# A change to a kernel

A Trainium2 kernel in raw Bass. Each change is traced through the code before it is run; then its result is given, and at the end why.

## The inputs

From the reference program:

~~~python
D_MODEL = 1024
BATCH = 1
SEQ = 256
DEPTH = 2
DEC_BATCH = 8
DEC_SEQ = 8
PAST_LEN = 1024
PAGE_SIZE = 128
N_MIXERS = 2
N_SWA_LAYERS = (DEPTH + 1) // 2
N_GLA_LAYERS = DEPTH // 2
SWA_HEAD_DIM = 64
SWA_HEADS = D_MODEL // SWA_HEAD_DIM
SWA_KV_HEADS = SWA_HEADS // 4
SWA_GROUP = SWA_HEADS // SWA_KV_HEADS
WINDOW = 128
SWA_BLOCK = 128
ROPE_THETA = 10000.0
GLA_HEADS = 4
GLA_KEY_DIM = D_MODEL // 2
GLA_VAL_DIM = D_MODEL
GLA_DK = GLA_KEY_DIM // GLA_HEADS
GLA_DV = GLA_VAL_DIM // GLA_HEADS
GLA_GATE_RANK = 16
GLA_GATE_NORMALIZER = 16.0
GLA_CHUNK = 64
N_EXPERTS = 64
TOP_K = 8
N_GROUPS = 8
TOPK_GROUPS = 4
EXPERT_FF = D_MODEL // 4
SHARED_FF = EXPERT_FF
ROUTED_SCALE = 2.5
MOE_BLOCK = 128
NORM_EPS = 1e-6
kernel_name = "hybrid_swa_gla_moe_adaln_step"
_drawn_inputs = setup_inputs
def setup_inputs(seed: int = 0) -> dict:
    key = jax.random.key(seed)
    ks = iter(jax.random.split(key, 40))
    f32 = jnp.float32
    def nrm(shape, scale):
        return jax.random.normal(next(ks), shape, f32) * scale
    D = D_MODEL
    qkv_w = (SWA_HEADS + 2 * SWA_KV_HEADS) * SWA_HEAD_DIM
    gla_in = 2 * GLA_KEY_DIM + 2 * GLA_VAL_DIM
    return {
        "x_prompt": nrm((BATCH, SEQ, D), 1.0),
        "x_sample": nrm((DEC_BATCH, DEC_SEQ, D), 1.0),
        "c_prompt": nrm((BATCH, D), 1.0),
        "c_sample": nrm((DEC_BATCH, D), 1.0),
        "cache_swa_k": nrm((N_SWA_LAYERS, DEC_BATCH, WINDOW, SWA_KV_HEADS, SWA_HEAD_DIM), 1.0),
        "cache_swa_v": nrm((N_SWA_LAYERS, DEC_BATCH, WINDOW, SWA_KV_HEADS, SWA_HEAD_DIM), 1.0),
        "state_gla": nrm((N_GLA_LAYERS, DEC_BATCH, GLA_HEADS, GLA_DK, GLA_DV), 0.5),
        "norm_mix_g": 1.0 + nrm((DEPTH, D), 0.05),
        "norm_ffn_g": 1.0 + nrm((DEPTH, D), 0.05),
        "final_g": 1.0 + nrm((D,), 0.05),
        "ada_w": nrm((DEPTH, D, 6 * D), 0.5 * D ** -0.5),
        "ada_b": nrm((DEPTH, 6 * D), 0.02),
        "swa_wqkv": nrm((N_SWA_LAYERS, D, qkv_w), D ** -0.5),
        "swa_sinks": nrm((N_SWA_LAYERS, SWA_HEADS), 0.5),
        "swa_wo": nrm((N_SWA_LAYERS, SWA_HEADS * SWA_HEAD_DIM, D), (SWA_HEADS * SWA_HEAD_DIM) ** -0.5),
        "gla_win": nrm((N_GLA_LAYERS, D, gla_in), D ** -0.5),
        "gla_wa1": nrm((N_GLA_LAYERS, D, GLA_GATE_RANK), D ** -0.5),
        "gla_wa2": nrm((N_GLA_LAYERS, GLA_GATE_RANK, GLA_KEY_DIM), GLA_GATE_RANK ** -0.5),
        "gla_ba": nrm((N_GLA_LAYERS, GLA_KEY_DIM), 0.1),
        "gla_norm_g": 1.0 + nrm((N_GLA_LAYERS, GLA_DV), 0.05),
        "gla_wo": nrm((N_GLA_LAYERS, GLA_VAL_DIM, D), GLA_VAL_DIM ** -0.5),
        "moe_router": nrm((DEPTH, D, N_EXPERTS), D ** -0.5),
        "moe_bias": nrm((DEPTH, N_EXPERTS), 0.01),
        "moe_wg": nrm((DEPTH, N_EXPERTS, D, EXPERT_FF), D ** -0.5),
        "moe_wu": nrm((DEPTH, N_EXPERTS, D, EXPERT_FF), D ** -0.5),
        "moe_wd": nrm((DEPTH, N_EXPERTS, EXPERT_FF, D), EXPERT_FF ** -0.5),
        "shared_wg": nrm((DEPTH, D, SHARED_FF), D ** -0.5),
        "shared_wu": nrm((DEPTH, D, SHARED_FF), D ** -0.5),
        "shared_wd": nrm((DEPTH, SHARED_FF, D), SHARED_FF ** -0.5),
    }
def setup_inputs(seed=0):
    import zlib
    import numpy as np
    out = dict(_drawn_inputs(seed))
    spreads = {}
    factors = {'swa_sinks': 7.515}
    for name, (base, spread) in spreads.items():
        noise = np.random.default_rng([zlib.crc32(name.encode()), seed]).standard_normal(out[name].shape)
        drawn = base * np.exp(spread * noise) if base else spread * noise
        out[name] = __import__('jax').numpy.asarray(drawn.astype(out[name].dtype))
    for name, factor in factors.items():
        out[name] = (out[name] * factor).astype(out[name].dtype)
    return out
~~~

## The kernel

This version passes the check below. Parts that the changes do not touch are left out, as marked.

~~~python
from contextlib import ExitStack
import concourse.bass as bass
import numpy as np
from concourse import mybir
F32 = mybir.dt.float32
F32R = mybir.dt.float32r
BF16 = mybir.dt.bfloat16
I32 = mybir.dt.int32
ALU = mybir.AluOpType
ACT = mybir.ActivationFunctionType
AX = mybir.AxisListType
P = 128
D = 1024
KC = D // P
SEQ = 256
DB, DT = 8, 8
NS = DB * DT
# ... lines 18 to 24 left out
NE, FF = 64, 256
NGRP = 8
NGU, NDN, DN_EARLY = 6, 5, 5
DN_PLACE = (3, 4, 0, 1, 2)
NFIX = 2
EPS = 1e-6
BIG = 1000.0
# ... lines 32 to 44 left out
def pass_plan(l):
    n96, light = WIDE[l], len(LIGHT_AT)
    first64 = NFIX + n96
    first32 = NE - n96 - 2 * light
    fixed = [[(r, 64) for r in range(NFIX)]]
    last64 = first32 - light
    wide = [[(NFIX + i, 96), (NE - 1 - i, 32)] for i in range(n96)]
# ... lines 52 to 87 left out
CONSTS = dict(
    lead=dict(ident=128, ones=128, fold=32, eps=1),
    moe=dict(slot=128, token=448, part=9, ecol=1, keycol=1, keyrow=64, caprow=64),
    start=dict(upper=128, upper2=128),
    swa=dict(cos=96, sin=96, mask0=128, mask1=256, maskc=128, maskn=120),
    caps=dict(caprow1=64),
    gla=dict(tri=128, tri8=64, reset=320, rowsel=4),
)
def const_layout():
    at, out, ranges = 0, {}, {}
    for part, sizes in CONSTS.items():
        lo = at
        for k, n in sizes.items():
            out[k] = (at, n)
            at += n
        ranges[part] = (lo, at)
    return out, ranges, at
def const_table():
    lay, _, n = const_layout()
    c = np.zeros((P, n), np.float32)
    def put(name, a):
        a = np.asarray(a, np.float32).reshape(a.shape[0], -1)
        c[:a.shape[0], lay[name][0]:lay[name][0] + a.shape[1]] = a
    i, j = np.arange(P)[:, None], np.arange(P)[None, :]
    put("ident", i == j)
    put("ones", np.ones((P, P)))
    put("fold", i % 32 == np.arange(32)[None, :])
    put("eps", np.full((P, 1), EPS))
    put("upper", i < j)
    put("upper2", i[:64] < j % 64)
    put("slot", np.broadcast_to(np.arange(P) - BIG, (P, P)))
    free = -np.ones(NS)
    put("token", np.broadcast_to(np.concatenate([np.arange(SEQ), free, SEQ + np.arange(NS), free]), (P, 448)))
# ... lines 121 to 127 stand in the diff
        put(name, np.broadcast_to(np.array(room), (P, NE)))
    half = HD // 2
    inv = (np.float32(10000.0) ** (-np.arange(half, dtype=np.float32) / np.float32(half))).astype(np.float32)
    pos = np.zeros((3, P), np.float32)
    pos[0], pos[1] = np.arange(P), P + np.arange(P)
    pos[2, :NS] = 1024 + np.arange(NS) % DT
    ang = (pos[:, :, None] * inv[None, None, :]).astype(np.float32)
    put("cos", np.cos(ang).transpose(1, 0, 2))
    put("sin", np.sin(ang).transpose(1, 0, 2))
    put("mask0", np.where(j <= i, 0.0, NEG))
    s = np.arange(2 * P)[None, :]
    rel = i + P - s
    put("mask1", np.where((rel >= 0) & (rel <= WIN), 0.0, NEG))
    t = i % DT
    put("maskc", np.where(j >= t, 0.0, NEG))
    w = np.arange(120)[None, :] - 56
    put("maskn", np.where((w >= 0) & (w <= t), 0.0, NEG))
    put("tri", i <= j)
    a, b = np.arange(NS)[:, None], np.arange(NS)[None, :]
    put("tri8", (a // DT == b // DT) & (a <= b))
    tok = np.arange(T)
    put("reset", np.broadcast_to(np.where((tok == 0) | (tok == P) | ((tok >= SEQ) & (tok % DT == 0)), 0.0, 1.0), (P, T)))
    put("rowsel", a // DT % 4 == np.arange(4)[None, :])
    return c
def blocks(w):
    k, n = w.shape[0] // P, w.shape[1] // 512
    return w.reshape(k, P, n, 512).transpose(2, 1, 0, 3).reshape(n, P, k * 512)
def laid_out(x):
# ... lines 156 to 175 left out
    out["shared_up"] = np.stack([blocks(np.concatenate([g, u], 1))[0] for g, u in zip(f["shared_wg"], f["shared_wu"])])
# ... lines 177 to 184 left out
    up = [f[n].reshape(2, NE, P, KC * FF) for n in ("moe_wg", "moe_wu")]
    out["moe_up"], out["moe_wd"] = np.concatenate(up, 3), f["moe_wd"]
    return {k: np.ascontiguousarray(v, np.float32) for k, v in out.items()}
class Flag:
    def __init__(self, handle):
        self.h, self.n = handle, 0
    def up(self, ins, k=1):
# ... lines 192 to 194 left out
    def wait(self, eng, n=None):
# ... lines 196 to 198 left out
def decoder_step(nc, a, debug=None):
    with ExitStack() as ctx:
# ... lines 201 to 209 left out
        bank = [pair[i // 2][:, i % 2, :] for i in range(4)]
        ybank = ctx.enter_context(nc.psum_tensor("ybank", [P, 2, 512], F32))
# ... lines 212 to 229 left out
        def cc(name):
            at, n = lay[name]
            part = next(p for p, (lo, hi) in const_range.items() if lo <= at < hi)
            lo = const_range[part][0]
            return csts[part][:, at - lo:at - lo + n]
        def const_load(part, c):
# ... lines 236 to 239 left out
            def _(pool):
                aux_in.up(pool.dma_start(csts[part][:, :], a["consts"][:, lo:hi]), 16)
        ident, ones = cc("ident"), cc("ones")
# ... lines 243 to 249 left out
        def stream(slot, parts, used=None):
            @block.sync
            def _(sp):
                if last_item[slot]:
                    sp.wait_ge(*last_item[slot])
                for dst, src in parts(gu_ring[:, slot, :].rearrange("p (k n) -> p k n", n=512)):
                    slot_in[slot].up(sp.dma_start(dst, src), 16)
# ... lines 257 to 275 left out
        def squares(act, i):
            act.activation(spare[:, i:i + 1], cc("eps"), ACT.Sqrt)
# ... lines 278 to 291 left out
        def root(act, i, b):
# ... lines 293 to 295 left out
            act.activation(rstd[:, :], b[:, 0:T], ACT.Sqrt, scale=1.0 / (32 * D), bias=cc("eps")).then_inc(N["root_full"], 1)
            if i:
                act.activation(spare[:, 4 + i:5 + i], cc("eps"), ACT.Sigmoid if i % 2 else ACT.Exp)
# ... lines 299 to 302 left out
        def scaled_dve(dve, i, scale, shift):
# ... lines 304 to 311 left out
            dve.tensor_tensor(s, s, bc_t(shift[:, :, 1:NC_]), ALU.add).then_inc(N["hs_full"], 1)
# ... lines 313 to 322 left out
        def gated_add(dve, m, src, gate):
            dve.scalar_tensor_tensor(xT[:, m, 0:SEQ], src[:, 0:SEQ], gate[:, m, 0:1], xT[:, m, 0:SEQ], ALU.mult, ALU.add)
# ... lines 325 to 328 left out
            dve.tensor_tensor(xT[:, m, SEQ:T], xT[:, m, SEQ:T], part_, ALU.add).then_inc(N["x_full"], 1)
# ... lines 330 to 334 left out
        def out_projection(i, slots, src, gate, scale, shift, ready):
            b_sum, seen = bank[2], {}
            @block.tensor
            def _(pe):
                for m in range(KC):
# ... lines 340 to 348 left out
                    seen[m] = (who.h, who.up(last))
# ... lines 350 to 383 left out
        def ada_part(pe, n):
# ... lines 385 to 396 left out
            ada_used[n] = item_used.up(last)
# ... lines 398 to 402 left out
        def ada_fold(pe, n):
            if ends_group(n):
                g = group_of[n]
                pe.wait_ge(A["copied"], g + 1)
                for j in range(4):
                    last = pe.matmul(ada_bank(n)[:, 32 * j:32 * j + 32], asb[g % 2][:, j * P:(j + 1) * P], cc("fold"), start=True, stop=True)
                last.then_inc(A["folded"], 1)
        def ada_mod(dve, n):
# ... lines 411 to 415 left out
            step = rounds[1] - rounds[0]
            dve.wait_ge(A["folded"], g + 1)
            dve.tensor_tensor(mod[l][:, :, :].rearrange("p (x j) c -> p x j c", j=4)[:, r:r + step * (c - 1) + 1:step],
                              ada_bank(n)[:, 0:P].rearrange("p (j n) -> p j n", n=32)[:, :, 0:NC_ * c].rearrange("p j (x c) -> p x j c", c=NC_),
                              vt1[:, 48 * l:48 * l + 48].rearrange("p (x j) -> p x j", j=4)[:, r:r + step * (c - 1) + 1:step]
                              .unsqueeze(3).to_broadcast([P, c, 4, NC_]),
                              ALU.add).then_inc(A["mod_full"], 1)
            if g in gain_after:
# ... lines 424 to 426 left out
                dve.scalar_tensor_tensor(s, s, 1.0, vt2[:, row:row + hi - lo].unsqueeze(2).to_broadcast([P, hi - lo, NC_]),
                                         ALU.add, ALU.mult).then_inc(A["mod_full"], 1)
                dve.wait_ge(A["mod_full"], mod_at(n))
        qkv_last, attention_read, states_out = [], [], []
        def front():
# ... lines 432 to 435 left out
            with ExitStack() as c:
# ... lines 437 to 476 left out
                def _(pool):
# ... lines 478 to 483 left out
                    aux_in.up(pool.dma_start(csts["moe"][:, :], a["consts"][:, lo:hi]), 16)
                    aux_in.up(pool.dma_start(router[:, :, :].rearrange("p k n -> p (k n)"), a["router"][0]), 16)
                    aux_in.up(pool.dma_start(biasr[:, :, :].rearrange("p l e -> p (l e)"), a["moe_bias"]), 16)
# ... lines 487 to 502 left out
                    for dst, lo in ((a["swa_k_prompt"], 1024), (a["swa_v_prompt"], 1280)):
                        stored.up(pool.dma_start(dst[0, 0].rearrange("s h d -> s (h d)"), qkv[:, 1, lo:lo + 256]), 16)
                    for dst, lo in ((a["swa_k_sample"], 1024), (a["swa_v_sample"], 1280)):
                        for bq in range(DB):
                            stored.up(pool.dma_start(dst[0, bq, WIN - DT:WIN].rearrange("s h d -> s (h d)"),
                                                     qkv[DT * bq:DT * bq + DT, 2, lo:lo + 256]), 16)
                    for new, old in ((a["swa_k_sample"][0], cK), (a["swa_v_sample"][0], cV)):
                        stored.up(pool.dma_start(new[:, 0:WIN - DT].rearrange("b s h d -> b s (h d)"),
# ... lines 511 to 514 left out
                def _(pe):
# ... lines 516 to 539 left out
                    def project(g):
# ... lines 541 to 563 left out
                        if g >= 5:
                            qkv_last.append(item_used.up(last))
# ... lines 566 to 682 left out
                def _(act):
# ... lines 684 to 738 left out
                    act.activation(spare[:, 8:9], cc("eps"), ACT.Exp)
# ... lines 740 to 768 left out
                def _(dve):
                    dve.memset(condT[:, :, :], 0.0).then_inc(F["cond"], 1)
                    reciprocal_root(dve, 0)
                    for half, n in enumerate((2, 3)):
# ... lines 773 to 779 left out
                        last = dve.tensor_tensor(s_, s_, bc_t(mod[0][:, lo:hi, 1:NC_], 4), ALU.add)
# ... lines 781 to 783 left out
                    def rope(i, steps_=(0, 1, 2)):
# ... lines 785 to 794 left out
                        cos = cc("cos")[0:tn, 32 * t:32 * t + 32].unsqueeze(1).to_broadcast([tn, 20, 32])
                        sin = cc("sin")[0:tn, 32 * t:32 * t + 32].unsqueeze(1).to_broadcast([tn, 20, 32])
# ... lines 797 to 804 left out
                        dve.tensor_tensor(x2, r4[2][0:tn, :, :], r4[3][0:tn, :, :], ALU.add).then_inc(F["roped"], 1)
# ... lines 806 to 810 left out
                    dve.tensor_tensor(qkv[0:NS, 2, 1024:1536], qkv[0:NS, 2, 1024:1536], GROUP_BANK[4][0:NS, :], ALU.add).then_inc(F["half_added"], 1)
                    rope(1)
                    ada_mod(dve, 8)
                    dve.tensor_copy(upper_b[:, 0, :], cc("upper"))
                    dve.tensor_copy(upper_b[:, 1, :], cc("upper2"))
                    dve.tensor_copy(upper_b[:, 2, :], ones)
                    for i in range(U + 3):
                        if 2 <= i <= 4:
                            rope(2, (i - 2,))
                        if i < U:
# ... lines 821 to 825 left out
                            if kind == "prompt":
                                m = cc("mask1" if x else "mask0").unsqueeze(1).to_broadcast([P, 2, nk])
                                last = dve.scalar_tensor_tensor(s[:, :, 0:nk], bk[:, :, 0:nk], HD ** -0.5, m, ALU.mult, ALU.add)
                            else:
                                dve.scalar_tensor_tensor(s[:, 0, 0:P], bk[:, 0, 0:P], HD ** -0.5, cc("maskc"), ALU.mult, ALU.add)
                                last = dve.scalar_tensor_tensor(s[:, 0, P:P + NS], bk[:, 0, P:P + NS], HD ** -0.5,
                                                                cc("maskn")[:, 56 - DT * x:120 - DT * x], ALU.mult, ALU.add)
# ... lines 833 to 862 left out
        def gla():
            with ExitStack() as c:
# ... lines 865 to 910 left out
                def _(pool):
                    aux_in.up(pool.dma_start(wa[:, :], a["wa"]), 16)
                    lo, hi = const_range["caps"]
                    aux_in.up(pool.dma_start(cc("caprow"), a["consts"][:, lo:hi]), 16)
                    aux_in.up(pool.dma_start(router[:, :, :].rearrange("p k n -> p (k n)"), a["router"][1]), 16)
# ... lines 916 to 937 left out
                def token_major(pe, chunks, done):
# ... lines 939 to 941 left out
                    for g in range(5):
# ... lines 943 to 950 left out
                        else:
# ... lines 952 to 954 left out
                            item_used.up(last, 2)
                        yield
                @block.tensor
                def _(pe):
# ... lines 959 to 974 left out
                    for n in range(4):
# ... lines 976 to 980 left out
                        if n == 3:
                            item_used.up(last)
# ... lines 983 to 1171 left out
                def _(dve):
# ... lines 1173 to 1176 left out
                    for n in range(4):
                        q_p, q_s = qk[:, n, 0:SEQ], qk[:, n, SEQ:T].rearrange("p (b t) -> p b t", t=DT)
                        dve.scalar_tensor_tensor(q_p, q_bank[n][:, T:T + 1].to_broadcast([P, SEQ]), DK ** -0.5, q_p, ALU.mult, ALU.add)
                        last = dve.scalar_tensor_tensor(q_s, q_bank[n][:, T + 1:T + NC_].unsqueeze(2).to_broadcast([P, DB, DT]), DK ** -0.5, q_s,
                                                        ALU.mult, ALU.add)
# ... lines 1182 to 1191 left out
                    for h in range(GH):
                        dve.tensor_tensor_scan(b_[:, h, :], cc("reset"), g_[:, h, :], 0.0, ALU.mult, ALU.add).then_inc(G["b_full"], 1)
# ... lines 1194 to 1240 left out
                    tri = cc("tri")
# ... lines 1242 to 1253 left out
                    dve.tensor_tensor(ats[:, :, :], bank[6][0:NS, 0:GH * NS].rearrange("p (h t) -> p h t", h=GH),
                                      cc("tri8")[0:NS, :].unsqueeze(1).to_broadcast([NS, GH, NS]), ALU.mult).then_inc(G["samp_full"], 1)
                    def keys_by_row(i):
# ... lines 1257 to 1259 left out
                        dve.tensor_tensor(km2[0:NS, 512 * (i % 2):512 * (i % 2) + 512].rearrange("p (d n) -> p d n", d=4),
                                          bank[7][0:NS, h * P:(h + 1) * P].unsqueeze(1).to_broadcast([NS, 4, P]),
                                          cc("rowsel")[0:NS, 0:4].unsqueeze(2).to_broadcast([NS, 4, P]), ALU.mult)
# ... lines 1263 to 1273 left out
                    def state(n):
                        h, dd = n // 2, n % 2
                        dve.wait_ge(G["st_psum"], n + 1)
                        for x in range(2):
                            for d in range(2):
                                bq = 4 * x + 2 * dd + d
                                s = s0[h][:, bq, :]
                                last = dve.scalar_tensor_tensor(s, s, ebl[:, h, 1 + bq:2 + bq], st_bank(n, x)[:, DV * d:DV * d + DV], ALU.mult, ALU.add)
                        last.then_inc(G["st_full"], 1)
                    def sums(h):
                        dve.tensor_scalar(stt[:, 1, h, :], stt[:, 0, h, :], 1.0 / DV, EPS, ALU.mult, ALU.add).then_inc(G["scan_step"], 1)
                        dve.wait_ge(G["scan_step"], 5 + h)
                        dve.reciprocal(stt[:, 1, h, :], stt[:, 1, h, :]).then_inc(G["sum_full"], 1)
                    def prompt(u):
# ... lines 1288 to 1292 left out
                        else:
                            dve.scalar_tensor_tensor(sp_[:, h, :], sp_[:, h, :], ebl[:, h, 0:1], s, ALU.mult, ALU.add).then_inc(G["sp_full"], 1)
# ... lines 1295 to 1313 left out
                def _(pool):
# ... lines 1315 to 1321 left out
                    for h in range(GH):
                        pool.wait_ge(G["sp_full"], 5 + h)
                        stored.up(pool.dma_start(a["gla_state_prompt"][0, 0, h], sp_[:, h, :]), 16)
# ... lines 1325 to 1337 left out
        SEMS = ("r_psum", "r_sig", "tok_psum", "tok_hi", "tok_lo", "sh_psum", "sh_silu", "sh_h", "topk_full",
                "cnt_psum", "pw_full", "pw_psum", "pwT_full", "perm_full", "sort_psum", "order_full", "h_kept",
# ... lines 1340 to 1342 left out
        S = {n: sem(n) for n in SEMS}
# ... lines 1344 to 1369 left out
        def expert_stream(l, dn_ring):
            w_up, wd = a["moe_up"][l], a["moe_wd"][l]
            @block.sync
            def _(sp):
# ... lines 1374 to 1378 left out
                for r in range(NFIX):
                    d = dn_of[(l, r)][0]
                    sp.dma_start(dn_ring[:, DN_PLACE[d], :], wd[r].rearrange("(p f) n -> p (f n)", p=P)).then_inc(down_in[d].h, 16)
                for r in range(NFIX):
# ... lines 1383 to 1405 left out
                for i in range(NFIX, NGU):
# ... lines 1407 to 1409 left out
                up, down = NGU, DN_EARLY
                for p in range(NP):
                    for r, _ in PASSES[l][p]:
                        if up < NE:
                            load_up(LOAD_ORDER[l][up])
                            up += 1
# ... lines 1416 to 1423 left out
        def shared_stream(l):
            def gate_up(dst):
                return [(dst.rearrange("p k n -> p (k n)"), a["shared_up"][l])]
            shared_in[l] = stream_next(gate_up)
        W0, W1, W2 = bank[7], bank[0], bank[1]
        acc = {(0, 0): bank[4], (0, 1): bank[5], (1, 0): bank[2], (1, 1): bank[3],
               (2, 0): bank[6][0:NS, :], (2, 1): bank[6][NS:P, :]}
        def moe(l):
            with ExitStack() as c:
# ... lines 1433 to 1443 left out
                shw = item(sg_)
                shd = dn_ring[:, DN_PLACE[shd_d], :].rearrange("p (f n) -> p f n", f=2)
                def step(ins):
                    settled(nc.vector, ins)
                with ExitStack() as c1:
                    tok32 = [sb(f"tok32_{t}", [P, D], c=c1) for t in range(2)] + [hbuf[:, KC * T:KC * T + D]]
                    slc, mm = (sb(n, [P, 3, NE], c=c1) for n in ("slc", "mm"))
                    mb2 = sb("mb2", [P, 3, 2, NE], BF16, c=c1)
                    t8 = sb("t8", [P, 24, 8], c=c1)
                    gs, gm, m8 = (sb(n, [P, 3, 8], c=c1) for n in ("gs", "gm", "m8"))
                    gr = sb("gr", [P, 3, 8], c=c1)
                    sm = sb("sm", [P, 3, 2], c=c1)
                    sigT = sb("sigT", [P, 2, P], c=c1)
                    pw = sb("pw", [P, 3, 2, NE], c=c1)
                    pwT = sb("pwT", [P, 3, P], c=c1)
                    keyr, over, perm = (sb(n, [P, NE], c=c1) for n in ("keyr", "over", "perm"))
                    cols = sb("cols", [P, 8], c=c1)
                    ones_b = upper_b[:, 2, :]
                    asb[:] = [None, sb("asb_moe", [P, 512], c=c1)]
                    @block.gpsimd
                    def _(pool):
                        normed(pool, 2 * l + 1)
                        pool.dma_start(h_saved, hbuf[:, 0:KC * T]).then_inc(S["h_kept"], 16)
                        pool.wait_ge(S["order_full"], l + 1)
                        for t, (t0, tn) in enumerate(TILES):
                            pool.wait_ge(S["tok_hi"], 6 * l + 2 * t + 2)
                            if t == 2:
                                pool.wait_ge(S["tok_lo"], 3 * l + 2)
# ... lines 1472 to 1478 stand in the diff
                        for k in range(KC):
                            chunk_normed(pe, 2 * l + 1, k)
                            for t in range(2):
                                last = pe.matmul(logit[64 * t:64 * t + 64, 0:P], router[:, k, :], hT[:, k, P * t:P * t + P],
                                                 start=(k == 0), stop=(k == KC - 1))
                        last.then_inc(S["r_psum"], 1)
                        normed(pe, 2 * l + 1)
                        for k in range(KC):
                            last = pe.matmul(logit2, router[:, k, :], hT[:, k, SEQ:T], start=(k == 0), stop=(k == KC - 1))
                        last.then_inc(S["r_psum"], 1)
                        def token_rows(n):
                            t, k4 = n // 2, n % 2
                            b = (W0, W1)[n % 2]
                            t0, tn = TILES[t]
                            if n >= 2:
                                pe.wait_ge(S["tok_hi"], 6 * l + n - 1)
                            for j in range(4):
                                last = pe.transpose(b[0:tn, j * P:(j + 1) * P], hT[:, 4 * k4 + j, t0:t0 + tn], ident)
                            last.then_inc(S["tok_psum"], 1)
                        token_rows(0)
                        token_rows(1)
                        pe.wait_ge(S["r_sig"], 2 * l + 1)
                        pe.transpose(W2[:, 0:64], sigT[0:64, 0, :], ident[0:64, 0:64])
                        pe.transpose(R1, sigT[64:P, 0, :], ident[64:P, 64:P])
                        pe.wait_ge(S["r_sig"], 2 * l + 2)
                        pe.transpose(W2[:, 64:128], sigT[0:64, 1, :], ident[0:64, 0:64]).then_inc(S["r_psum"], 1)
                        def shared_up(f, u, ks):
                            for k in ks:
                                last = pe.matmul(bank[2 + 2 * f + u][:, 0:T], shw[:, k, FF * u + P * f:FF * u + P * f + P], hT[:, k, :],
                                                 start=(k == 0), stop=(k == KC - 1))
                            return last
                        slot_in[sg_].wait(pe, sg_n)
                        shared_up(0, 0, range(2))
                        for n in range(2, 6):
                            token_rows(n)
                            if n == 2:
                                for x in ada_pair(2 * l + 1):
                                    ada_fold(pe, x)
# ... lines 1517 to 1544 stand in the diff
                        last.then_inc(S["pw_psum"], 1)
                        shared_up(1, 0, range(KC))
                        pe.wait_ge(S["pwT_full"], l + 1)
                        for t in range(3):
                            for u in range(2):
                                last = pe.matmul((W2, W1)[u][:, 64 * t:64 * t + 64], pwT[64 * u:64 * u + 64, t, :],
                                                 perm[64 * u:64 * u + 64, :], start=True, stop=True)
                        last.then_inc(S["sort_psum"], 1)
                        pe.wait_ge(A["mod_full"], mod_at(19 + 4 * l))
                        shared_up(1, 1, range(KC)).then_inc(S["sh_psum"], 1)
                        item_used.up(pe.drain())
                    @block.scalar
                    def _(act):
                        act.wait_ge(S["r_psum"], 3 * l + 1)
                        act.activation(sigT[:, 0, :], logit[:, 0:P], ACT.Sigmoid).then_inc(S["r_sig"], 1)
                        act.wait_ge(S["r_psum"], 3 * l + 2)
                        act.activation(sigT[0:NE, 1, :].rearrange("p (u t) -> p u t", u=2), logit2.unsqueeze(1).to_broadcast([NE, 2, NS]),
                                       ACT.Sigmoid).then_inc(S["r_sig"], 1)
                        for x in ada_pair(2 * l + 1):
                            ada_copy(act, x)
                        for n, (t, k4) in enumerate((t, k4) for t in range(3) for k4 in range(2)):
                            b = (W0, W1)[n % 2]
                            tn = TILES[t][1]
                            hi = htok[:, t, 0, :] if t < 2 else htok2[0:NS, :]
                            src = b[0:tn, :].rearrange("p (a m) -> p m a", m=8)
                            act.wait_ge(S["tok_psum"], 6 * l + n + 1)
                            act.copy(tok32[t][0:tn, :].rearrange("p (m a) -> p m a", m=8)[:, :, 64 * k4:64 * k4 + 64], src)
                            act.copy(hi.rearrange("p (m a) -> p m a", m=8)[:, :, 64 * k4:64 * k4 + 64], src).then_inc(S["tok_hi"], 1)
                        act.wait_ge(S["sh_psum"], 2 * l + 1)
                        act.activation(ovh[:, 0, :], bank[2][:, 0:T], ACT.Silu).then_inc(S["sh_silu"], 1)
                        act.wait_ge(S["pw_psum"], l + 1)
                        act.copy(pwT[:, :, :], W1[:, 0:384].rearrange("p (t n) -> p t n", n=P)).then_inc(S["pwT_full"], 1)
                        act.copy(wpartS[:, :, 3:6, :], cc("part").rearrange("p (s u) -> p s u", u=3).unsqueeze(3).to_broadcast([P, 3, 3, NE]))
                        act.wait_ge(S["sort_psum"], 2 * l + 2)
                        act.copy(wovS[:, :, :], W1[:, 0:192].rearrange("p (t e) -> p t e", t=3)).then_inc(S["w_parts"], 1)
                        act.wait_ge(S["sh_psum"], 2 * l + 2)
                        act.activation(ovh[:, 1, :], bank[4][:, 0:T], ACT.Silu).then_inc(S["sh_silu"], 1)
                    @block.vector
                    def _(dve):
                        dve.wait_ge(S["r_psum"], 3 * l + 3)
                        dve.tensor_tensor(slc[:, 0:3:2, :], W2[:, 0:P].rearrange("p (t e) -> p t e", e=NE),
                                          biasr[:, l, :].unsqueeze(1).to_broadcast([P, 2, NE]), ALU.add)
                        step(dve.tensor_tensor(slc[:, 1, :], R1, biasr[:, l, :], ALU.add))
                        flat = slc[:, :, :].rearrange("p t e -> p (t e)")
                        for g in range(24):
                            last = dve.max(t8[:, g, :], flat[:, 8 * g:8 * g + 8])
                        step(last)
                        t8g = t8[:, :, :].rearrange("p (t g) n -> p t g n", t=3)
                        step(dve.tensor_tensor(gs[:, :, :], t8g[:, :, :, 0], t8g[:, :, :, 1], ALU.add))
                        for t in range(3):
                            last = dve.max(m8[:, t, :], gs[:, t, :])
                        step(last)
                        step(dve.memset(m8[:, :, 4:8], -NEG))
                        for t in range(3):
                            last = dve.match_replace(gr[:, t, :], m8[:, t, :], gs[:, t, :], 3 * NEG)
                        step(last)
                        step(dve.tensor_tensor(gm[:, :, :], gr[:, :, :], gs[:, :, :], ALU.is_equal))
                        sl4 = slc[:, :, :].rearrange("p t (g e) -> p t g e", e=8)
                        step(dve.scalar_tensor_tensor(sl4, gm[:, :, :].unsqueeze(3).to_broadcast([P, 3, 8, 8]), NEG, sl4, ALU.mult, ALU.add))
                        for t in range(3):
                            last = dve.max(m8[:, t, :], slc[:, t, :])
                        step(last)
                        for t in range(3):
                            last = dve.match_replace(mm[:, t, :], m8[:, t, :], slc[:, t, :], 3 * NEG)
                        step(last)
                        for u in range(2):
                            last = dve.tensor_tensor(mb2[:, :, u, :], mm[:, :, :], slc[:, :, :], ALU.not_equal)
# ... lines 1612 to 1620 stand in the diff
                        w_ = pw[:, :, 1, :]
                        dve.tensor_tensor(w_[:, 0:3:2, :], W2[:, 0:P].rearrange("p (t e) -> p t e", e=NE), mb2[:, 0:3:2, 0, :], ALU.mult)
                        step(dve.tensor_tensor(w_[:, 1, :], R1, mb2[:, 1, 0, :], ALU.mult))
                        dve.tensor_reduce(sm[:, :, 0], w_, AX.X, ALU.add)
                        dve.wait_ge(S["sort_psum"], 2 * l + 1)
                        dve.tensor_copy(order[0:1, :], W0[0:1, 384:448]).then_inc(S["order_full"], 1)
                        dve.wait_ge(S["order_full"], l + 1)
                        step(dve.reciprocal(sm[:, :, 1], sm[:, :, 0]))
                        dve.scalar_tensor_tensor(w_, w_, 2.5, sm[:, :, 1:2].to_broadcast([P, 3, NE]), ALU.mult, ALU.mult)
                        dve.wait_ge(S["cnt_psum"], 2 * l + 2)
                        dve.scalar_tensor_tensor(pw[:, :, 0, :], W1[:, 0:192].rearrange("p (t e) -> p t e", e=NE), -BIG, mb2[:, :, 0, :],
                                                 ALU.add, ALU.mult).then_inc(S["pw_full"], 1)
                        step(dve.tensor_tensor(over[0:1, :], W0[0:1, 448:512], cc("caprow")[0:1, :], ALU.subtract))
                        step(dve.tensor_reduce(cols[0:1, 3:4], over[0:1, :], AX.X, ALU.max))
                        dve.tensor_scalar(excess[0:1, 0:1], cols[0:1, 3:4], 0.0, None, ALU.max)
                        for x in ada_pair(2 * l + 1):
                            ada_mod(dve, x)
                        dve.wait_ge(S["sh_silu"], 2 * l + 1)
                        dve.tensor_tensor(ovh[:, 0, :], ovh[:, 0, :], bank[3][:, 0:T], ALU.mult).then_inc(S["sh_h"], 1)
                        dve.wait_ge(S["sort_psum"], 2 * l + 2)
                        pos_ = W2[:, 0:192].rearrange("p (t e) -> p t e", t=3)
                        step(dve.tensor_copy(posS[:, :, :], pos_))
                c2 = ExitStack()
                sel = sb("sel", [P, 3, 4 * max(PITCH)], F32R, c=c2)
                gt = sb("gt", [P, 448], F32R, c=c2)
                yhi, ylo = (sb(n, [P, 2, 512], F32R, c=c2) for n in ("yhi", "ylo"))
                hh = sb("hh", [P, FF], c=c2)
                free = router[:, :, :].rearrange("p k e -> p (k e)")
                sg, hTs = free[:, 0:FF], free[:, FF:2 * FF].rearrange("p (f s) -> p f s", s=P)
                selb = sb("selb", [P, 3, 4 * P], BF16, c=c2)
                wsl_all = sb("wsl", [P, 2, 2], c=c2)
                wsl = [wsl_all[:, i, :] for i in range(2)]
                wall = rstd[:, 0:96].rearrange("p (j n) -> p j n", j=4)
                dg = hbuf[:, 3 * D:3 * D + T]
                any_left, rest_pe, rest_act, rest_dve = rest(l, dn_ring, wovS, dg, ovh)
                xg = hbuf[:, :].rearrange("p (b u s) -> p b u s", b=4, s=P)
                def tokens_of(p, k):
                    q, j = BATCH_OF[p]
                    if q == 0:
                        return xg[:, j, k, :]
                    if q % 2:
                        return xg[:, (k // 2 + 2 * (q == 1)) % 4, 4 * (k % 2) + j, :]
                    return xg[:, j, 4 * (k % 2) + k // 2, :]
# ... lines 1664 to 1670 left out
                def fill_source(q, f):
                    n, w = BATCHES[q], PITCH[q]
                    b = (W1, W2)[f % 2]
# ... lines 1674 to 1688 left out
                def _(pe):
                    def fill(q, f):
                        b = (W1, W2)[f % 2]
# ... lines 1692 to 1698 left out
                    def slot_weights(q):
                        for j in range(BATCHES[q]):
                            ranks = [r for r, _ in PASSES[l][BATCH_START[q] + j]]
                            n6, at = 6 * len(ranks), 256 + 24 * j
                            for s, (t0, tn) in enumerate(TILES):
                                last = pe.matmul(W0[:, at:at + n6].rearrange("p (e u) -> p e u", u=6), selb[0:tn, s, P * j:P * j + P],
# ... lines 1705 to 1761 left out
                    for p in range(NP):
# ... lines 1763 to 1777 left out
                        for k in range(KC):
                            if p == NP - 1 and k == KC // 2:
                                pe.wait_ge(last_half, 16 * (l + 1))
                            for r, o, n in groups:
                                w = gu_ring[:, gu_of[(l, r)][0], :].rearrange("p (u k n) -> p k u n", u=2, n=FF)
                                last = pe.matmul(W0[o:o + n, :], tokens_of(p, k)[:, o - back_by[r]:o - back_by[r] + n], w[:, k, :, :],
# ... lines 1784 to 1801 left out
                        def turn_hidden():
                            pe.wait_ge(S["hh_full"], l * NP + p + 1)
                            for f in range(2):
                                last = pe.transpose(W0[:, f * P:(f + 1) * P], hh[:, f:FF:2], ident)
# ... lines 1806 to 1821 left out
                        for half in range(2):
                            if half and fills:
                                pe.wait_ge(S["fill_dve"], (filled(q + 1, fills[-1]) + 1) // 2)
                            for f in range(2):
                                for r, o, n in groups:
                                    w0 = D * f + 512 * half
                                    last = pe.matmul((W1, W2)[half][o:o + n, :], hTs[:, f, o:o + n],
# ... lines 1829 to 1836 left out
                    keep_awake(pe, W0, 2)
                @block.scalar
                def _(act):
# ... lines 1840 to 1842 left out
                    def weights_out(q):
                        n = BATCHES[q]
                        act.copy(wall[:, 0:n, 0:18], W0[:, 256:256 + 24 * n].rearrange("p (j n) -> p j n", n=24)[:, :, 0:18]).then_inc(S["wall_full"], 1)
# ... lines 1846 to 1850 left out
                    for p in range(NP):
# ... lines 1852 to 1855 left out
                        act.activation(sg, W0[:, 0:FF], ACT.Silu).then_inc(S["silu_full"], 1)
# ... lines 1857 to 1859 left out
                        act.copy(hTs, W0[:, 0:FF].rearrange("p (f s) -> p f s", s=P)).then_inc(S["hT_full"], 1)
                        if last_of(p):
                            weights_out(q + 1)
                        for half in range(2):
                            act.wait_ge(S["y_full"], 2 * (l * NP + p) + half + 1)
                            act.copy(yhi[:, half, :], (W1, W2)[half]).then_inc(S["y_high"], 1)
# ... lines 1866 to 1868 left out
                def _(dve):
                    def select(q):
                        w = PITCH[q]
                        for h in range(BATCHES[q]):
                            for r, n, _, at in gathered(l, PASSES[l][BATCH_START[q] + h]):
                                last = dve.tensor_tensor(sel[:, :, h * w + at:h * w + at + n],
                                                         cc("slot")[:, 0:n].unsqueeze(1).to_broadcast([P, 3, n]),
                                                         posS[:, :, r:r + 1].to_broadcast([P, 3, n]), ALU.is_equal)
                        return last
                    def spread(q):
                        step(dve.memset(selb[:, :, 0:P * BATCHES[q]], 0.0))
# ... lines 1880 to 1891 left out
                    step(dve.tensor_copy(wpartS[:, :, 0, :], wovS[:, :, :]))
                    step(dve.tensor_tensor(wtmp, wovS[:, :, :], wpartS[:, :, 0, :], ALU.subtract))
                    step(dve.tensor_copy(wpartS[:, :, 1, :], wtmp))
# ... lines 1895 to 1904 left out
                    step(dve.tensor_tensor(wtmp, posS[:, :, :], cc("caprow").unsqueeze(1).to_broadcast([P, 3, NE]), ALU.subtract))
                    step(dve.tensor_scalar(wtmp, wtmp, -BIG, None, ALU.is_ge))
                    step(dve.tensor_tensor(wovS[:, :, :], wovS[:, :, :], wtmp, ALU.mult))
                    def slot_out(p):
                        j = BATCH_OF[p][1]
                        for x, (r, n, o) in enumerate(places(PASSES[l][p])):
                            last = dve.tensor_reduce(wsl[p % 2][o:o + n, :], wall[o:o + n, j, 6 * x:6 * x + 6].rearrange("p (g v) -> p g v", v=3),
                                                     AX.X, ALU.add)
                        last.then_inc(S["wsl_full"], 1)
                    dve.wait_ge(S["tr_full"], l * (NP + 1) + 1)
                    step(select(1))
# ... lines 1916 to 1918 left out
                    for p in range(NP):
# ... lines 1920 to 1924 left out
                        dve.scalar_tensor_tensor(hh[:, :], sg, wsl[p % 2][:, 0:1], W0[:, FF:2 * FF], ALU.mult, ALU.mult).then_inc(S["hh_full"], 1)
                        for f in fills_in(p)[1::2]:
                            fill_out(q + 1, f)
                        for half in range(2):
                            dve.wait_ge(S["y_high"], 2 * (l * NP + p) + half + 1)
                            dve.tensor_tensor(ylo[:, half, :], (W1, W2)[half], yhi[:, half, :].bitcast(F32), ALU.subtract).then_inc(S["y_low"], 1)
                            if half == 0:
                                dve.tensor_scalar(gt[:, :], cc("token"), wsl[p % 2][:, 1:2], None, ALU.is_equal).then_inc(S["gt_full"], 1)
# ... lines 1933 to 1936 left out
                        if last_of(p) and q + 2 < NB:
                            step(select(q + 2))
# ... lines 1939 to 1974 left out
        def back(pe, l, i, acct, m):
# ... lines 1976 to 1984 left out
            for t in range(2):
                last = pe.transpose((W0, bank[6])[m % 2][:, t * P:(t + 1) * P], acct[:, t, m * P:(m + 1) * P], ident)
            last.then_inc(S["back_psum"], 1)
        def gated_back(dve, l, gate, add):
            for m in range(KC):
                if m % 4 == 0:
                    h = m // 4
                    dve.wait_ge(S["back_psum"], 10 * l + 5 * h + 1)
                    settled(dve, dve.tensor_tensor(add[:, :, :].rearrange("p k (b t) -> p k b t", t=DT),
                                                   bank[h][:, 0:4 * NS].rearrange("p (k b t) -> p k b t", k=4, t=DT),
                                                   bc_t(gate[:, m:m + 4, 1:NC_], 4), ALU.mult))
                    dve.tensor_tensor(xT[:, m:m + 4, SEQ:T], xT[:, m:m + 4, SEQ:T], add[:, :, :], ALU.add)
                dve.wait_ge(S["back_psum"], 10 * l + m + m // 4 + 2)
                dve.scalar_tensor_tensor(xT[:, m, 0:SEQ], (W0, bank[6])[m % 2][:, 0:SEQ], gate[:, m, 0:1], xT[:, m, 0:SEQ],
                                         ALU.mult, ALU.add).then_inc(N["x_full"], 1)
        def next_norm(c, l, i, acct, gate, scale, shift):
# ... lines 2001 to 2003 left out
            add = sb("add", [P, 4, NS], c=c)
            u = gu_ring[:, u_slot[0], 0:KC * (T + NC_)].rearrange("p (k n) -> p k n", n=T + NC_)
            add_v = add[:, :, :].rearrange("p k (b t) -> p k b t", t=DT)
            @block.tensor
            def _(pe):
# ... lines 2009 to 2027 left out
                item_used.up(last)
            @block.scalar
            def _(act):
                act.activation(spare[:, i:i + 1], cc("eps"), ACT.Sqrt)
# ... lines 2032 to 2039 left out
            def _(dve):
# ... lines 2041 to 2046 left out
                for m in range(KC):
                    if m % 4 == 0:
# ... lines 2049 to 2052 left out
                        dve.tensor_tensor(xT[:, m:m + 4, SEQ:T], xT[:, m:m + 4, SEQ:T], add[:, :, :], ALU.add)
                    dve.wait_ge(S["back_psum"], 10 * l + m + m // 4 + 2)
                    dve.scalar_tensor_tensor(xT[:, m, 0:SEQ], (W0, bank[6])[m % 2][:, 0:SEQ], gate[:, m, 0:1], xT[:, m, 0:SEQ],
                                             ALU.mult, ALU.add).then_inc(N["x_full"], 1)
# ... lines 2057 to 2062 left out
                dve.tensor_tensor(sample_view(hT), sample_view(hT), bc_t(shift[:, :, 1:NC_]), ALU.add).then_inc(N["hs_full"], 1)
        def final(c, l, i, acct, gate):
# ... lines 2065 to 2071 left out
            add = sb("add", [P, 4, NS], c=c)
# ... lines 2073 to 2088 left out
            def _(act):
                act.activation(spare[:, i:i + 1], cc("eps"), ACT.Sqrt)
# ... lines 2091 to 2100 left out
                act.activation(stt[:, 3, :], stt[:, 2, :], ACT.Sqrt, scale=1.0 / D, bias=cc("eps")).then_inc(N["root_full"], 1)
# ... lines 2102 to 2105 left out
            def _(dve):
                dve.memset(stt[:, :, :], 1.0).then_inc(E["y_full"], 1)
                gated_back(dve, l, gate, add)
# ... lines 2109 to 2114 left out
                dve.tensor_tensor(stt[:, 2, :], stt[:, 0, :], stt[:, 1, :], ALU.add).then_inc(N["part_full"], 1)
# ... lines 2116 to 2134 left out
        def rest(l, dn_ring, wovS, dg, ovh):
            w_in, rows, dg_in, up_in, silu_in, h_in, sums_in = (sem(f"rest_{n}{l}") for n in ("w", "rows", "dg", "up", "silu", "h", "sums"))
# ... lines 2137 to 2143 left out
            def rest_act(act, left):
                act.wait_ge(S["y_full"], 2 * (l + 1) * NP)
                with act.If(left):
                    for k in range(KC):
                        act.dma_start(hT[16 * k:16 * k + 16, :, :], h_saved.rearrange("(a j) (k t) -> k a j t", j=KC, k=KC)[k]).then_inc(w_in, 16)
                    with act.Fori(0, NE) as it:
# ... lines 2150 to 2152 left out
                        for f in range(2):
                            act.wait_ge(up_in, it * 2 + (f + 1))
                            act.activation(ovh[:, f, :], W1[:, 0:T], ACT.Silu).then_inc(silu_in, 1)
                        act.wait_ge(sums_in, it + 1)
            def rest_dve(dve, left):
                with dve.If(left):
                    with dve.Fori(0, NE) as it:
# ... lines 2160 to 2163 left out
                        for f in range(2):
# ... lines 2165 to 2167 left out
                            dve.tensor_tensor(ovh[:, f, :], ovh[:, f, :], W0[:, 0:T], ALU.mult).then_inc(h_in, 1)
                        dve.wait_ge(sums_in, it + 1)
            def rest_pe(pe, left):
                with pe.If(left):
                    pe.wait_ge(S["y_low"], 2 * (l + 1) * NP)
                    with pe.Fori(0, NE) as it:
                        pe.wait_ge(dg_in, it + 1)
                        for t, (t0, tn) in enumerate(TILES):
                            last = pe.matmul(W0[:, t0:t0 + tn], ones[0:tn, :], dg[0:tn, t0:t0 + tn], start=True, stop=True)
                        last.then_inc(rows, 1)
                        pe.wait_ge(w_in, it * 32 + (32 + 16 * KC))
                        for f in range(2):
                            if f:
                                pe.wait_ge(h_in, it * 4 + 2)
                            for u, b in ((0, W1), (1, W2)):
# ... lines 2183 to 2266 left out
~~~

## The check

Each version is built for the chip and then run in the instruction-level simulator with its race detector on. The run must end, and the outputs must be finite and agree with the reference within bounds. A version can fail by a data race, a semaphore race, a deadlock, NaN or inf, wrong values, a read of memory that it has not written, or a refusal by the build. The simulator fills memory that was never written with NaN and refuses most reads of bytes that still belong to an earlier tile.

## Change 1, to the kernel above

~~~diff
--- before.py
+++ after.py
@@ -121,7 +121,7 @@
     put("part", np.stack([np.stack([np.arange(P), np.full(P, t * P), np.zeros(P)], 1) for t in range(3)], 1))
     e = np.arange(P) % NE
     put("ecol", e[:, None])
-    ahead = np.where(np.arange(NE) < NFIX, 64.0 * 1024.0, 0.0)
+    ahead = 64.0 * 1024.0 * np.maximum(NFIX - np.arange(NE), 0)
     put("keycol", (NE - 1 - e + ahead[e])[:, None])
     put("keyrow", np.broadcast_to(NE - 1 - np.arange(NE) + ahead, (P, NE)))
     for name, room in zip(("caprow", "caprow1"), ROOMS):
@@ -1472,7 +1472,7 @@
                             hi = htok[:, t, 0, :] if t < 2 else htok2[0:NS, :]
                             lo = htok[:, t, 1, :] if t < 2 else htok2[NS:P, :]
                             pool.tensor_tensor(lo, tok32[t][0:tn, :], hi.bitcast(F32), ALU.subtract).then_inc(S["tok_lo"], 1)
-                    logit, logit2, R1 = bank[6], bank[4][0:NE, 0:NS], bank[6][:, 256:320]
+                    logit, logit2, R1, count = bank[6], bank[4][0:NE, 0:NS], bank[6][:, 256:320], bank[4]
                     @block.tensor
                     def _(pe):
                         aux_in.wait(pe)
@@ -1517,28 +1517,28 @@
                             if n < 5:
                                 shared_up(0, 0, (n,))
                         shared_up(0, 0, (5,))
-                        pe.wait_ge(S["tok_hi"], 6 * l + 6)
                         pe.wait_ge(S["topk_full"], l + 1)
                         up, up2 = upper_b[:, 0, :], upper_b[:, 1, :]
                         m0, m1, m2 = mb2[:, 0, 0, :], mb2[:, 1, 0, :], mb2[0:NS, 2, 0, :]
-                        pe.matmul(W0[:, 192:256], ones_b, m0, start=True, stop=False)
-                        pe.matmul(W0[:, 192:256], ones_b, m1, start=False, stop=False)
-                        pe.matmul(W0[:, 192:256], ones_b[0:NS, :], m2, start=False, stop=True)
+                        pe.matmul(count[:, 192:256], ones_b, m0, start=True, stop=False)
+                        pe.matmul(count[:, 192:256], ones_b, m1, start=False, stop=False)
+                        pe.matmul(count[:, 192:256], ones_b[0:NS, :], m2, start=False, stop=True)
                         for t, (t0, tn) in enumerate(TILES):
-                            last = pe.matmul(W0[:, 256:258], mb2[0:tn, t, :, :].rearrange("p u e -> p (u e)"), ones_b[0:tn, 0:2], start=(t == 0), stop=(t == 2))
+                            last = pe.matmul(count[:, 256:258], mb2[0:tn, t, :, :].rearrange("p u e -> p (u e)"), ones_b[0:tn, 0:2], start=(t == 0), stop=(t == 2))
                         last.then_inc(S["cnt_psum"], 1)
+                        pe.wait_ge(S["tok_hi"], 6 * l + 6)
                         pe.matmul(W1[:, 0:64], up, m0, start=True, stop=True)
                         pe.matmul(W1[:, 64:128], ones_b, m0, start=True, stop=False)
                         pe.matmul(W1[:, 64:128], up, m1, start=False, stop=True)
                         pe.matmul(W1[:, 128:192], ones_b, m0, start=True, stop=False)
                         pe.matmul(W1[:, 128:192], ones_b, m1, start=False, stop=False)
                         pe.matmul(W1[:, 128:192], up2[0:NS, :], m2, start=False, stop=True).then_inc(S["cnt_psum"], 1)
-                        shared_up(0, 0, range(6, KC))
-                        shared_up(0, 1, (0,))
+                        shared_up(0, 0, (6,))
                         pe.wait_ge(S["perm_full"], l + 1)
                         pe.matmul(W0[0:1, 384:448], cc("ecol")[0:NE, :], perm[0:NE, :], start=True, stop=True)
                         pe.matmul(W0[0:1, 448:512], cols[0:NE, 2:3], perm[0:NE, :], start=True, stop=True).then_inc(S["sort_psum"], 1)
-                        shared_up(0, 1, range(1, KC)).then_inc(S["sh_psum"], 1)
+                        shared_up(0, 0, (7,))
+                        shared_up(0, 1, range(KC)).then_inc(S["sh_psum"], 1)
                         pe.wait_ge(S["pw_full"], l + 1)
                         for t in range(3):
                             last = pe.transpose(W1[:, t * P:(t + 1) * P], pw[:, t, :, :].rearrange("p u e -> p (u e)"), ident)
@@ -1612,9 +1612,9 @@
                         last.then_inc(S["topk_full"], 1)
                         dve.wait_ge(S["topk_full"], l + 1)
                         dve.wait_ge(S["cnt_psum"], 2 * l + 1)
-                        dve.scalar_tensor_tensor(keyr[:, :], W0[:, 192:256], 64.0, cc("keyrow"), ALU.mult, ALU.add)
-                        dve.tensor_copy(cols[:, 2:3], W0[:, 256:257])
-                        step(dve.scalar_tensor_tensor(cols[:, 0:1], W0[:, 256:257], 64.0, cc("keycol"), ALU.mult, ALU.add))
+                        dve.scalar_tensor_tensor(keyr[:, :], count[:, 192:256], 64.0, cc("keyrow"), ALU.mult, ALU.add)
+                        dve.tensor_copy(cols[:, 2:3], count[:, 256:257])
+                        step(dve.scalar_tensor_tensor(cols[:, 0:1], count[:, 256:257], 64.0, cc("keycol"), ALU.mult, ALU.add))
                         step(dve.tensor_scalar(over[:, :], keyr[:, :], cols[:, 0:1], None, ALU.is_gt))
                         step(dve.tensor_reduce(cols[:, 1:2], over[:, :], AX.X, ALU.add))
                         dve.tensor_scalar(perm[:, :], cc("token")[:, 0:NE], cols[:, 1:2], None, ALU.is_equal).then_inc(S["perm_full"], 1)
~~~

### Trace

1. The diff, hunk by hunk.
- Hunk 1: `ahead` changes from 65536 for both fixed experts to 131072 for e = 0 and 65536 for e = 1. It feeds the constants `keycol` and `keyrow`.
- Hunk 2: a new name `count` = `bank[4]`, the same bank as `logit2` = `bank[4][0:NE, 0:NS]`.
- Hunk 3a: the six count matmuls move from `W0` (`bank[7]`) to `count`, columns 192:256 and 256:258. The wait `tok_hi >= 6l+6` moves from before them to after `last.then_inc(S["cnt_psum"], 1)`.
- Hunk 3b: `shared_up(0, 0, 7)` and `shared_up(0, 1, 0)` move behind the two `W0[0:1, ...]` sort matmuls. This touches `bank[2]`, `bank[3]`, `sort_psum` and `sh_psum`.
- Hunk 4: three VectorE reads move from `W0` to `count`, with the same columns.

2. Keys. The key is 64·count + (63 − e) + ahead[e]. A count is at most 320 tokens, so 64·320 + 63 = 20543, below 65536. Expert 0 has a key of at least 131135. Expert 1 lies between 65598 and 86078. All other keys are at most 20541. Every key is below 2^24, exact in fp32, and distinct. The rank `cols[:, 1:2]` is therefore still a permutation, now with expert 0 at rank 0 and expert 1 at rank 1 always. Does that fit the weights? `expert_stream` loads `wd[r]` for `r in range(NFIX)` by static index, so rank r = expert r is the natural match. `keyrow` and `keycol` use the same `ahead`. No fault arises here.

3. Does the first count matmul race ScalarE's read of `logit2` in `bank[4]`? ScalarE runs `act.activation(sigT[0:NE, 1, :]..., logit2...).then_inc(S["r_sig"], 1)`, the second increment of the layer. TensorE has `pe.wait_ge(S["r_sig"], 2 * l + 2)` before the transpose into `W2[:, 64:128]`, which is well ahead of the count matmuls. For l = 0 the value is 2, and for l = 1 it is 4. That wait closes it.

4. Written bits in `bank[4]`. The Trainium skill, "PSUM — Partial Sum Buffer", states that a first matmul clears the bits of the whole bank on the quadrants it writes, and leaves the data alone. Group A (192:256) starts with `start=True` and finishes its three matmuls before group B begins. Group B (256:258) has `start=(t == 0)`, M = 128 columns of `mb2` (u e), and three trips t = 0, 1, 2. The groups never interleave. No other matmul targets `bank[4]` between them, since `shared_up(0, u)` writes `bank[2 + u]`. All 128 partitions of both column ranges are written before hunk 4 reads them.

5. VectorE reads of `count`. They stand behind `dve.wait_ge(S["cnt_psum"], 2 * l + 1)`, raised by the last matmul of group B. The Trainium skill, "TensorE: Matmul & The Clock Gate", states that matmuls complete in program order, so group A is covered too. Each instruction has one PSUM input and one or no SBUF input, which is legal for VectorE. While these reads run, TensorE writes `W1` (`bank[0]`) and `bank[2]`, both other banks.

6. The next writer of `bank[4]` is `shared_up(1, 0, range(KC))`, with bank index 2 + 2·1 + 0 = 4. It starts with `start=True` over columns 0:320, which covers 192:258. Can it overwrite the counts early? It is issued after `pe.wait_ge(S["perm_full"], l + 1)` and `pe.wait_ge(S["pw_full"], l + 1)`. On VectorE the three reads end in `step(...)` on the third, then two more steps, then the increment of `perm_full`. `perm` depends on `keyr` through `over`. The body of `settled` is left out; it is used throughout as a completion wait. The middle read, `tensor_copy(cols[:, 2:3], ...)`, precedes the stepped instruction on the same queue, in the arrangement it already had against the `W0` sort matmuls. `perm_full` orders the overwrite. ScalarE's Silu of `bank[4]` waits for `sh_psum >= 2l+2`, which comes after all of this.

7. The moved wait on `tok_hi`. What did it guard? `token_rows(n)` writes `(W0, W1)[n % 2]`, and ScalarE raises `tok_hi` after copying tile n. The values for l = 0 are 1 to 6. n = 4 uses `W0` (tok_hi 5) and n = 5 uses `W1` (tok_hi 6). Between the old and new positions only the count matmuls stand. They read `mb2` and `ones_b`, under `topk_full`, and no longer write `W0` or `W1`. The first `W1[:, 0:64]` matmul follows the wait directly, and the `W0[0:1, 384:448]` matmul comes later still. VectorE no longer reads `W0` before `sort_psum`, so it cannot meet ScalarE's copy out of `W0`. The other side: VectorE may now read `bank[4]` while ScalarE still copies from banks 7 and 0, which are distinct.

8. Does the earlier `cnt_psum` release other VectorE work too soon? After `perm_full`, VectorE reads `W2` (`bank[1]`) and `R1` (`bank[6]`), whose writers are covered by `r_psum >= 3l+3`. ScalarE's token copies touch neither bank. The SBUF targets `keyr`, `cols`, `over`, `perm`, `pw` and `sm` are separate tensors from `tok32` and `htok`. The banks behind `ada_bank` are left out. Its printed users here are `ada_fold` at n == 2, `ada_copy` before the token copies, and `ada_mod` after `pw_full`. If `ada_bank` were `bank[4]`, the fold results in columns 0:128 would be read late, near the `pe.wait_ge(A["mod_full"], ...)` that precedes `shared_up(1, 1)` into `bank[5]`. `shared_up(1, 0)` overwrites columns 0:320 of `bank[4]` before that wait, so fold results awaited there cannot sit in `bank[4]`.

9. The `shared_up` chains. `bank[2]` receives k = 0, 1, then 2, 3, 4 (n < 5), 5, 6, and 7 after the sort matmuls. That is eight terms with `start` at 0 and `stop` at 7. The matmuls in between go to banks 7, 0 and 4, so no bit of `bank[2]` is cleared. `bank[3]` receives k = 0 to 7 in one run. `sh_psum` is raised on its last matmul, after k = 7 of `bank[2]`, so the Silu of `bank[2]` at `sh_psum >= 2l+1` sees the full sum.

10. Counts and cycles. Each layer still has two increments of `cnt_psum`, `sort_psum` and `sh_psum`, all from TensorE and in the same order. `tok_hi` 6l+6 depends only on `tok_psum` 6l+6, which is raised earlier. `perm_full` depends on the first `cnt_psum`, which now comes before that wait. The move adds no cycle.

11. Weighing. No race, wait mismatch or value change follows from the printed lines. The riskiest new access is the reuse of `bank[4]` for the counts. It is closed on the front by `pe.wait_ge(S["r_sig"], 2 * l + 2)` and on the back by `pe.wait_ge(S["perm_full"], l + 1)`. The version is expected to pass.

Verdict before the run: it passes the check (chance of passing: 85 in 100).

### Result

The version passed the check. It also gave the right result on a Trainium2 chip.

## Why change 1 passed

A near version failed with a data race:

~~~text
PsumBankConflict: PSUM bank conflict (core 0): DVE READ(ybank) and the earlier PE WRITE(ybank) both use PSUM bank 4, partitions 0-31, and nothing orders them: the earlier instruction is PE instruction #718 and engine DVE is only synchronized with PE instructions through #713.
Prior Instruction I-3797 :  PE Matmult out=[dt.float32@ybank_set+128:[[1024, 128], [1, 64]]] in=[dt.bfloat16@s_mb2_0_set+128:[[384, 128], [1, 64]], dt.bfloat16@s_upper_b_0_set+256:[[384, 128], [1, 128]]] start_tensor_calc=False stop_tensor_calc=False tile_size=(128, 128) tile_position=(0, 0) 
[cut]
~~~

From that version to this one (the hunks that bear on the fault; one other is left out):

~~~diff
--- before.py
+++ after.py
@@ -1527,12 +1527,12 @@
                             last = pe.matmul(count[:, 256:258], mb2[0:tn, t, :, :].rearrange("p u e -> p (u e)"), ones_b[0:tn, 0:2], start=(t == 0), stop=(t == 2))
                         last.then_inc(S["cnt_psum"], 1)
-                        pe.matmul(count[:, 0:64], up, m0, start=True, stop=True)
-                        pe.matmul(count[:, 64:128], ones_b, m0, start=True, stop=False)
-                        pe.matmul(count[:, 64:128], up, m1, start=False, stop=True)
-                        pe.matmul(count[:, 128:192], ones_b, m0, start=True, stop=False)
-                        pe.matmul(count[:, 128:192], ones_b, m1, start=False, stop=False)
-                        pe.matmul(count[:, 128:192], up2[0:NS, :], m2, start=False, stop=True).then_inc(S["cnt_psum"], 1)
+                        pe.wait_ge(S["tok_hi"], 6 * l + 6)
+                        pe.matmul(W1[:, 0:64], up, m0, start=True, stop=True)
+                        pe.matmul(W1[:, 64:128], ones_b, m0, start=True, stop=False)
+                        pe.matmul(W1[:, 64:128], up, m1, start=False, stop=True)
+                        pe.matmul(W1[:, 128:192], ones_b, m0, start=True, stop=False)
+                        pe.matmul(W1[:, 128:192], ones_b, m1, start=False, stop=False)
+                        pe.matmul(W1[:, 128:192], up2[0:NS, :], m2, start=False, stop=True).then_inc(S["cnt_psum"], 1)
                         shared_up(0, 0, (6,))
-                        pe.wait_ge(S["tok_hi"], 6 * l + 6)
                         pe.wait_ge(S["perm_full"], l + 1)
                         pe.matmul(W0[0:1, 384:448], cc("ecol")[0:NE, :], perm[0:NE, :], start=True, stop=True)
~~~

The weakest place is the new tenancy of `bank[4]` under the name `count`, where TensorE writes and VectorE reads right after the first `cnt_psum` increment. The rule comes from the Trainium skill, "PSUM — Partial Sum Buffer": two engines on one bank and quadrant at once collide, even on disjoint columns.

In the passing version VectorE reads `count[:, 192:256]` and `count[:, 256:257]` behind `dve.wait_ge(S["cnt_psum"], 2 * l + 1)`. The six matmuls that follow that increment target `W1`, which is `bank[0]`, behind `pe.wait_ge(S["tok_hi"], 6 * l + 6)`. TensorE returns to `bank[4]` only with `shared_up(1, 0, range(KC))`, after the waits on `perm_full` and `pw_full`. The earlier reader of `logit2` is covered by `pe.wait_ge(S["r_sig"], 2 * l + 2)`.

The near version sent those six matmuls to `count[:, 0:192]`. The message names I-3797, a write at offset 128 of `ybank`, 64 columns wide, with `ones_b` (offset 256) and `mb2` at offset 128, neither start nor stop: `pe.matmul(count[:, 128:192], ones_b, m1, start=False, stop=False)`. It is PE #718, the fifth matmul after #713, the last one VectorE had waited for. The VectorE reader is not quoted; it is likely the `keyr` read. The columns are disjoint, and the message agrees with the skill page.

The trace in hindsight. Step 5 decided it: "While these reads run, TensorE writes `W1` (`bank[0]`) and `bank[2]`, both other banks", which is exactly the property the near version lost. No conclusion of the trace is found false, but step 9's list of the matmuls in between, "banks 7, 0 and 4", is incomplete: it omits `ada_fold(pe, x)` at n == 2, which stands between k = 1 and k = 2 of `bank[2]` and writes `ada_bank`, whose body is left out. Step 6 rested on the left-out body of `settled`. Step 8 rested on the left-out `ada_bank` and inferred its place from a wait. Step 2 took the match of rank and expert for the fixed ranks from a partly printed `expert_stream`. The run with the race detector reported no conflict for any of these, and the correct values in the simulator and on the chip support the new key order for the inputs that were run.

To carry over. When a matmul result moves to another PSUM bank, list every TensorE write issued between the increment that releases the reader and the wait that follows the read, and check that none lands in that bank and quadrant, whatever its columns.
